# A change to a kernel

A Trainium2 kernel in raw Bass. Each change is traced through the code before it is run; then its result is given, and at the end why.

## The inputs

From the reference program:

~~~python
D_MODEL = 1024
BATCH = 1
SEQ = 256
DEPTH = 1
MLA_HEADS = 8
MLA_NOPE = 64
MLA_ROPE = 32
MLA_V = 64
MLA_QK = MLA_NOPE + MLA_ROPE
MLA_Q_RANK = 256
MLA_KV_RANK = 128
RET_HEADS = 4
RET_DK = 64
RET_DV = 128
CHUNK = 128
Q_BLOCK = 128
D_FF = 4 * D_MODEL
ROPE_BASE = 10000.0
EPS = 1e-5
MLA_WIDTH = MLA_HEADS * MLA_V
RET_WIDTH = RET_HEADS * RET_DV
MIX_WIDTH = MLA_WIDTH + RET_WIDTH
ALPHA = (2.0 * DEPTH) ** 0.25
BETA = (8.0 * DEPTH) ** -0.25
IN_SPLITS = (MLA_Q_RANK, MLA_KV_RANK, MLA_ROPE,
             RET_HEADS * RET_DK, RET_HEADS * RET_DK, RET_WIDTH, RET_WIDTH)
IN_WIDTH = sum(IN_SPLITS)
IN_OFFSETS = tuple(int(v) for v in np.cumsum(IN_SPLITS)[:-1])
N_META = 16
DN_HEADS = 4
DN_HEAD_DIM = 128
DN_WIDTH = DN_HEADS * DN_HEAD_DIM
DN_CONV = 4
DN_CHUNK = 64
SB_HEADS = 8
SB_HEAD_DIM = 64
SB_WIDTH = SB_HEADS * SB_HEAD_DIM
SB_BLOCK = 128
N_BRANCH = 2
IN_COLS = 4 * DN_WIDTH + 2 * DN_HEADS + 3 * SB_WIDTH + N_BRANCH * D_MODEL
COL_DN_V0 = 2 * DN_WIDTH
def setup_inputs(seed=0):
    out = dict(first_inputs(seed))
    for name, value in second_inputs(seed + 1).items():
        if name != "x":
            out[name + "_2"] = value
    return out
def setup_inputs(seed=0):
    import zlib
    import numpy as np
    out = dict(_drawn_inputs(seed))
    spreads = {}
    factors = {'b_ada': 5.507,
     'mla_q_norm': 8.0,
     'w_uq': 5.159,
     'mla_kv_norm': 8.0,
     'ret_gn_g': 8.0,
     'ret_gn_b': 33.669,
     'ln2_b': 2.765,
     'meta_tokens_2': 4.302,
     'b_gate_2': 8.0,
     'dn_a_log_2': 4.862,
     'dn_norm_g_2': 8.0,
     'ln1_b_2': 2.687,
     'router_group_b_2': 28.537,
     'router_expert_b_2': 32.023,
     'ln2_b_2': 2.852}
    for name, (base, spread) in spreads.items():
        noise = np.random.default_rng([zlib.crc32(name.encode()), seed]).standard_normal(out[name].shape)
        drawn = base * np.exp(spread * noise) if base else spread * noise
        out[name] = __import__('jax').numpy.asarray(drawn.astype(out[name].dtype))
    for name, factor in factors.items():
        out[name] = (out[name] * factor).astype(out[name].dtype)
    return out
~~~

## The kernel

This version passes the check below. Parts that the changes do not touch are left out, as marked.

~~~python
from collections import namedtuple
from contextlib import ExitStack
import numpy as np
import concourse.bass as bass
from concourse import mybir
ALU = mybir.AluOpType
ACT = mybir.ActivationFunctionType
AX = mybir.AxisListType.X
F32 = mybir.dt.float32
I32 = mybir.dt.int32
P = 128
DM = 1024
KD = DM // P
T = 2
NT = T * P
EPS = 1e-5
ALPHA = 2.0 ** 0.25
# ... lines 18 to 21 left out
RH, RDK, RDV = 4, 64, 128
# ... lines 23 to 42 left out
AT = chunk_plan()
FIXED = 6
BIG = 6
RANKED = NE - FIXED
# ... lines 47 to 62 left out
assert expert_plan() == AT["end"]
# ... lines 64 to 66 left out
    k = e - FIXED
    return k + BIG if k < RANKED - BIG else k - (RANKED - BIG)
PROJ = ((0, 416), (416, 928), (928, 1440), (1440, 1952))
# ... lines 70 to 76 stand in the diff
def _cols():
    n = 0
    for name, k in (("g0", 8), ("b0", 8), ("g1", 8), ("b1", 8), ("ge", 8), ("be", 8), ("g3", 8), ("b3", 8),
                    ("b_ada", 48), ("qg", 2), ("kvg", 1), ("conv", 48), ("b_gate", 16), ("c", 8)):
        COLS[name] = (n, k)
        n += k
    COLS["end"] = (n, 0)
_cols()
CONST = {}
def _consts():
    n = 0
    for name, k in (("ident", P), ("sbmul", P), ("ones", P), ("causal", P), ("decay", RH * P), ("xi", 2 * P), ("zeta", RH),
                    ("inv", RDK // 2), ("ucum", P), ("strict", P), ("m16", P), ("off16", P), ("causT", P),
                    ("sbadd", P), ("ntri", P), ("neg", 1), ("tie", 8), ("iota", 3 * P), ("tid", T), ("code", NE), ("tier", NE - 6), ("rank", NE - 6), ("order", NE - 6), ("gstart", 12), ("eye32", 32), ("num", 2)):
        CONST[name] = (n, k)
        n += k
    CONST["end"] = (n, 0)
_consts()
LN_ROWS = ("ln0", "ln1", "ln2", "emb", "ln3", "ln4")
def const_array():
# ... lines 97 to 106 left out
    sc = RDK ** -0.5
# ... lines 108 to 130 left out
    order = np.zeros(RANKED)
    for e in range(FIXED, NE):
        order[rank_at(e)] = e - FIXED
    put("order", order[None, :])
# ... lines 135 to 137 left out
def build(nc, IN, out):
    ctx = ExitStack()
    with ctx:
        def sb(name, shape, dt=F32):
            return ctx.enter_context(nc.sbuf_tensor(name, shape, dt))
# ... lines 143 to 149 stand in the diff
            ba_mm ba_ev sq nsq nr nrmd side_ev br_mm mg mgd z1 zc afv zl zk zm za zw zo zov lg_mm cmb
            cT cTv cB_mm cB_ev eg eu hid d_mm gains_v rt_x in_rt ug gains E01 ex01 kvn_tr kv_ev
            gram ab rd_mm rd_v rd_a u_mm uv landed8 s_mm sv vn_mm vn_v o_mm o_v os orv on on_tr
            mod_ev flag sel xg xgv sct yv yh idx hrow xr0 landed9 perm entries
            """.split()
        S = namedtuple("Semaphores", names)(*[ctx.enter_context(nc.semaphore("s_" + n)) for n in names])
        landed = [S.landed0, S.landed1, S.landed2, S.landed3, S.landed4, S.landed5, S.landed6, S.landed7,
                  S.landed8, S.landed9]
        psum = ctx.enter_context(nc.psum_tensor("psum", [P, 8, 512], F32))
        ring = sb("ring", [P, RING, CH])
        cst = sb("cst", [P, CONST["end"][0]])
        col = sb("col", [P, COLS["end"][0]])
        rowB = sb("rowB", [P, 2, 2, DM])
        gnB = sb("gnB", [P, 2, RH * RDV])
        X = sb("X", [P, T, DM])
        hT = sb("hT", [P, KD, L2])
# ... lines 166 to 172 left out
        def V(name, a=0, b=None):
            o, k = COLS[name]
            return col[:, o + a:o + (k if b is None else b)]
# ... lines 176 to 185 left out
        mv = small[:, 24:28].rearrange("p (t s) -> p t s", s=2)
# ... lines 187 to 193 left out
        diag = small[:, 208:336].rearrange("p (m j) -> p m j", m=4)
        A1 = small[:, 56:64]
        B1 = small[:, 64:72]
# ... lines 197 to 199 left out
        gst = small[:, 128:128 + 48].rearrange("p (n s) -> p n s", s=6)
# ... lines 201 to 214 left out
        mixT = arena(10752, KD, NT)
# ... lines 216 to 219 left out
        qnT = arena(13568, 2, NT)
        kvnT = arena(14080, NT)
# ... lines 222 to 233 left out
        gtB = arena(5632, 2, DM)
# ... lines 235 to 269 left out
        cdc = sm2[:, 220:236].rearrange("p (n c) -> p n c", c=2)
        oss = sm2[:, 236:244]
        orn = sm2[:, 244:252]
        dnG = sm2[:, 252:380]
# ... lines 274 to 279 stand in the diff
            return t + 1 if i == 1 else 2 * i + t
        def xn_count(i, t):
            return 6 + 2 * t + i - 4 if i in (3, 4) else 2 * (i - 1) + t + 1
        def tr_count(i, t):
            return 2 * (i - 1) + t + 1
# ... lines 285 to 311 left out
        def group_wait(eng, g):
            if ends_chunk(g):
                eng.wait_ge(S.used, GROUPS[g][0] + 1)
            else:
                eng.wait_ge(S.g2_mm, EARLY + sum(not ends_chunk(n) for n in range(g + 1)))
        def tok(t):
            return slice(0, META) if t == 2 else slice(META + t * P, META + (t + 1) * P)
# ... lines 319 to 347 left out
        def side_wait(eng, i):
            if i == 0:
                eng.wait_ge(S.g2_mm, EARLY)
            elif i % 4 == 3:
                eng.wait_ge(S.used, AT["dn_z"] + i // 4 + 1)
            else:
                eng.wait_ge(S.g2_mm, side_before + 3 * (i // 4) + i % 4 + 1)
        def pe_side(pe, mm, i):
            n = AT["dn_z"] + i // 4
            if i % 4 == 0:
                landed_wait(pe, n)
# ... lines 359 to 370 left out
            last.then_inc(S.used if i % 4 == 3 else S.g2_mm, 1)
# ... lines 372 to 379 left out
        def pe_second(pe, mm, transposes, out_proj, keep_warm):
            tr = nc.tensor.transpose
            transposes(4, 0, 1)
            landed_wait(pe, AT["sb_qkv"] + 2)
# ... lines 384 to 391 left out
            pe.wait_ge(S.hT, 4)
# ... lines 393 to 396 left out
            for g, (n, m, form) in enumerate(GROUPS):
                if g == 0 or ends_chunk(g - 1):
                    landed_wait(pe, n)
# ... lines 400 to 415 left out
                last.then_inc(S.used if ends_chunk(g) else S.g2_mm, 1)
# ... lines 417 to 647 left out
            def branch(i, m, o, src):
# ... lines 649 to 651 left out
                last.then_inc(S.br_mm if m < KD - 1 else S.used, 1)
            def delta_branch(m):
                if m == 0:
                    landed_wait(pe, AT["branch"])
# ... lines 656 to 686 left out
            landed_wait(pe, AT["branch"] + 1)
# ... lines 688 to 691 left out
        def act_second(act, link, ln_sqrt, act_hT):
            sc = nc.scalar
            act.wait_ge(S.g2_mm, 1)
            sc.copy(sbv[:, 0, :], b_(6)).then_inc(S.g2_ev, 1)
# ... lines 696 to 700 left out
            sc.activation(t2, t4, ACT.Exp, scale=-1.0).then_inc(S.ex01, 1)
# ... lines 702 to 719 left out
            for g in range(len(GROUPS)):
                evac(g)
                if g >= 3 and g - 3 < 12:
                    act.wait_ge(S.conv, g - 2)
                    sc.activation(cv[:, g - 3, :], cv[:, g - 3, :], ACT.Silu).then_inc(S.cvs, 1)
                if g == 14:
                    act.wait_ge(S.cvs, 8)
                    sc.activation(sqr[:, :, :], cv[:, 0:8, :], ACT.Square).then_inc(S.sq, 1)
# ... lines 728 to 740 left out
            sc.activation(kdN, kdN, ACT.Exp).then_inc(S.ex01, 1)
# ... lines 742 to 754 left out
            sc.copy(M2[0:META, 1024:1088], psum[0:META, 5, 0:64]).then_inc(S.rd_a, 1)
# ... lines 756 to 765 left out
            sc.copy(M3[:, 0:1024], psum[:, 3:5, :].rearrange("p a b -> p (a b)")).then_inc(S.rd_a, 1)
# ... lines 767 to 769 left out
            def log_keep(g):
# ... lines 771 to 775 left out
                for j in range(5):
                    x = lk[4 * g + j] if j < 4 else lkm[g]
                    sc.activation(x, x, ACT.Ln, bias=1.0).then_inc(S.zl, 1)
            def weights(g):
                act.wait_ge(S.za, 5 * g + 1)
                sc.activation(lkm[g], psum[:, 4, 0:NT], ACT.Exp).then_inc(S.zw, 1)
                for j in range(4):
                    act.wait_ge(S.zk, 4 * g + j + 1)
                    sc.activation(lk[4 * g + j], zk_at(4 * g + j), ACT.Exp).then_inc(S.zw, 1)
            log_keep(0)
            act.wait_ge(S.os, 1)
            sc.activation(orn, oss, ACT.Sqrt, bias=epsk, scale=1.0 / DD).then_inc(S.os, 1)
# ... lines 788 to 790 left out
            for t in range(T):
                ln_sqrt(5, t)
                act.wait_ge(S.xn_tr, tr_count(4, t))
# ... lines 794 to 796 left out
                last.then_inc(S.hT if t else S.hT0, 1)
            act_experts(act, link, ln_sqrt)
        def dve_second(dve, v, link, chain, residual, normalise, to_hT, proj_wait):
# ... lines 800 to 937 left out
            diag = lambda a: a.rearrange("p (n w) -> p n w", w=P)[:, 0:3:2, :]
# ... lines 939 to 1097 left out
        ORDER_AT, RANKS_AT = 3 * NE + 32, 4 * NE + 32
# ... lines 1099 to 1119 left out
        first = arena(6688, T, P)
# ... lines 1121 to 1179 left out
        def pe_gathered(pe, mm, keep_warm, last_gains):
# ... lines 1181 to 1259 left out
            def down(p, halves=(0, 1)):
# ... lines 1261 to 1268 left out
                for half in halves:
                    if p == NP - 1:
                        landed_wait(pe, DOWN[group[2 * half]])
                    for f in range(2):
                        for i, e in enumerate(group):
# ... lines 1274 to 1276 left out
                            if half == 1 and f == 1 and e % 2:
                                last.then_inc(S.used, 1)
# ... lines 1279 to 1300 left out
        def pe_dense(pe, mm):
# ... lines 1302 to 1306 left out
            def down(s):
                e = TURNS[s]
                n = DOWN[e]
                landed_wait(pe, n)
                if e in GROUPS_E[-1]:
                    landed_wait(pe, n + 1 if e in GROUPS_E[-1][:2] else n - 1)
# ... lines 1313 to 1319 left out
                last.then_inc(S.used if e % 2 else S.d_mm, 1)
            def gate_up(s):
                e = TURNS[s]
                n = GATE[e]
                landed_wait(pe, n)
                if n == LAST_GATES[0]:
                    landed_wait(pe, LAST_GATES[1])
# ... lines 1327 to 1337 left out
                last.then_inc(S.used, 1)
# ... lines 1339 to 1367 left out
        def act_gathered(act):
# ... lines 1369 to 1372 left out
            for p in range(NP):
                act.wait_ge(S.used, GATE[GROUPS_E[p][-1]] + 1)
# ... lines 1375 to 1379 left out
                if p < NP - 1:
                    act.wait_ge(S.used, DOWN[GROUPS_E[p][-1]] + 1)
# ... lines 1382 to 1390 left out
        def act_dense(act):
            act.wait_ge(S.hrow, 32)
            for s, e in enumerate(TURNS):
# ... lines 1394 to 1397 left out
                act.wait_ge(S.used, GATE[e] + 1)
# ... lines 1399 to 1401 left out
        def dve_experts(dve, v, link, chain, residual, normalise):
# ... lines 1403 to 1463 left out
            v.tensor_tensor(first, firsts[:, :, 0, :], firsts[:, :, 1, :], ALU.add).then_inc(S.cmb, 1)
# ... lines 1465 to 1467 left out
            order = psum[0:1, 5, ORDER_AT:ORDER_AT + RANKED]
            link(v.tensor_tensor(low[0:1, :], C("order")[0:1, :], order, ALU.subtract))
            v.scalar_tensor_tensor(perm[0:1, :], low[0:1, :], crowd[0:1, :], order, ALU.mult, ALU.add).then_inc(S.perm, 1)
# ... lines 1471 to 1494 left out
            def mean_and_gain(t):
                link(half_stats(t, 1))
                v.bn_aggr(mv[:, t, :], stat[:, t, :, :].rearrange("p n s -> p (n s)")).then_inc(S.ln_v, 1)
                dve.wait_ge(S.ln_v, ln_count(6, t))
# ... lines 1499 to 1527 left out
        def dve_gathered(dve, v, residual, choice_weights):
# ... lines 1529 to 1586 left out
            for p in range(NP):
# ... lines 1588 to 1594 left out
                if p >= 2:
                    dve.wait_ge(S.used, DOWN[GROUPS_E[p - 2][-1]] + 1)
# ... lines 1597 to 1604 left out
                dve.wait_ge(S.used, DOWN[GROUPS_E[p][-1]] + 1)
# ... lines 1606 to 1643 left out
        def pool_dense(pool):
            for s in range(NE):
                pool.wait_ge(S.eu, s + 1)
                pool.wait_ge(S.cB_ev, s + 1)
                if s >= 4:
                    if s % 2:
                        pool.wait_ge(S.used, DOWN[TURNS[s - 4]] + 1)
# ... lines 1651 to 1668 left out
        def ring_at(n):
            assert slots[n] < WHOLE
            return ring[:, slots[n], :] if slots[n] < RING else extra_slot[slots[n] - RING]
# ... lines 1672 to 1693 left out
        def landed_wait(eng, n):
            eng.wait_ge(landed[slots[n]], sum(16 * transfers(m) for m in range(n + 1) if slots[m] == slots[n]))
        @block.sync
        def _(sp):
            sp.dma_start(X[:, :, :], IN["x"].rearrange("(t p) d -> p t d", p=P)).then_inc(S.in_x, 16)
            sp.dma_start(C("ident"), IN["consts"][:, 0:P]).then_inc(S.in_cst, 16)
            sp.dma_start(crow, IN["c_row"]).then_inc(S.in_cst, 16)
            sp.dma_start(col[:, :], IN["cols"]).then_inc(S.in_col, 16)
# ... lines 1702 to 1706 left out
            def pieces():
                a, b = PIECED
                first_gate, second_gate = expert(gate_of[a]), expert(gate_of[b])
                for i, (lo, hi) in enumerate(SLOT_PIECES):
                    if i < 2:
                        sp.wait_ge(S.d_mm, i + 1)
                    else:
                        sp.wait_ge(S.used, AT["experts"] + 2)
# ... lines 1715 to 1732 left out
            for n in LOADS:
# ... lines 1734 to 1740 left out
                if earlier:
                    sp.wait_ge(S.used, earlier[-1] + 1)
# ... lines 1743 to 1769 left out
            for n in range(2 * T):
                t, f = n // 2, slice(n % 2 * 512, (n % 2 + 1) * 512)
                sp.wait_ge(S.xn, 10 + n + 1)
                sp.dma_start(out[t * P:(t + 1) * P, f], X[:, t, f]).then_inc(S.out_done, 16)
            sp.wait_ge(S.out_done, 16 * 2 * T)
        @block.gpsimd
        def _(pool):
            chain = [0]
            def link(ins):
                chain[0] += 1
                ins.then_inc(S.pool, 1)
                pool.wait_ge(S.pool, chain[0])
# ... lines 1782 to 1784 left out
            landed_wait(pool, AT["head"])
            pool.dma_start(cst[:, P:], IN["consts"][:, P:]).then_inc(S.in_pos, 16)
            def affine(i, count):
                buf = i % 2
                pool.wait_ge((S.in_row0, S.in_row1)[buf], 16 * (i // 2 + 1))
                pool.wait_ge(S.xn_tr, tr_count(count, 1))
# ... lines 1791 to 1793 left out
                nc.gpsimd.tensor_tensor(X[:, :, :], X[:, :, :], b, ALU.add).then_inc(S.affine, 1)
            pool.wait_ge(S.used, 5)
# ... lines 1796 to 1837 left out
        def _(pe):
            mm = nc.tensor.matmul
            def keep_warm(bank, count, width=512):
                for _ in range(count):
                    mm(psum[:, bank, 0:width], C("ident"), C("neg").broadcast_to([P, width]),
                       start=True, stop=True)
            def transposes(i, first=0, end=T):
# ... lines 1845 to 1851 stand in the diff
                    for k in range(KD):
                        last = nc.tensor.transpose(psum[:, 2 * t + k // 4, (k % 4) * P:(k % 4 + 1) * P],
                                                   X[:, t, k * P:(k + 1) * P], C("ident"))
                    last.then_inc(S.xn_tr, 1)
            def out_proj(name, src, norm, pairs):
                for half in range(2):
                    landed_wait(pe, AT[name] + half)
                for t in range(T):
                    for half in range(2):
                        if t == 1 and half == 1:
                            transposes(norm, 0, 1)
                        w = ring_at(AT[name] + half).rearrange("p (k n) -> p k n", k=KD)
                        for k in range(KD):
                            if t == 0 and half == 0 and k % 2 == 0:
                                pe.wait_ge(pairs, k // 2 + 1)
# ... lines 1867 to 1882 stand in the diff
                          start=True, stop=True)
            last.then_inc(S.cb_mm, 1)
            transposes(1)
            def proj(k, c, t):
                a, b = PROJ[c]
                return mm(psum[:, 2 * c + t, 0:b - a], hT[:, k, tok(t)], ring_at(AT["head"] + k)[:, 2048 + a:2048 + b],
                          start=(k == 0), stop=(k == KD - 1))
            TAIL = 6
            for k in range(TAIL):
                landed_wait(pe, AT["head"] + k)
                pe.wait_ge(S.hk, k + 1)
# ... lines 1894 to 1896 left out
                last.then_inc(S.used, 1)
            def proj_tail(c):
                for t in range(T):
                    for k in range(TAIL, KD):
                        if c == PROJ_ORDER[0] and t == 0:
                            landed_wait(pe, AT["head"] + k)
                        pe.wait_ge(S.hk, k + 1)
                        last = proj(k, c, t)
                        if c == PROJ_ORDER[-1] and t == 1:
                            last.then_inc(S.used, 1)
# ... lines 1907 to 1918 left out
            pe.wait_ge(S.qn, 1)
# ... lines 1920 to 1923 left out
            last.then_inc(S.qn_tr, 1)
# ... lines 1925 to 1931 left out
            for t in range(T):
                for h in range(RH):
                    r = slice(64 * (h % 2), 64 * (h % 2) + 64)
# ... lines 1935 to 1939 left out
            pe.wait_ge(S.pj_ev_v, 3)
            for h in range(RH):
                r = slice(64 * (h % 2), 64 * (h % 2) + 64)
# ... lines 1943 to 1949 stand in the diff
                    pe.wait_ge(S.meta_h, 1)
                if i == 3:
                    pe.wait_ge(S.pj_ev_v, 4)
                for k in range(2):
                    last = mm(psum[:, UQ_BANK[i], 0:384], qnT[:, k, t * P:(t + 1) * P],
                              wuq[:, k, half * 384:(half + 1) * 384], start=(k == 0), stop=(k == 1))
                last.then_inc(S.uq_mm, 1)
            for i in range(4):
# ... lines 1958 to 1961 left out
                else:
                    pe.wait_ge(S.kn_ev, i - 1)
# ... lines 1964 to 1967 left out
                last.then_inc(S.knope, 1)
# ... lines 1969 to 1983 left out
            for t in range(T):
                last = mm(b_(t), kvnT[:, t * P:(t + 1) * P], wukv[:, 512:1024], start=True, stop=True)
                last.then_inc(S.knope, 1)
            pe.wait_ge(S.rot, 1)
            pe.wait_ge(S.uq_ev, 4)
            pe.wait_ge(S.kn_ev, 5)
# ... lines 1990 to 1994 left out
            last.then_inc(S.rot_tr, 1)
            pe.wait_ge(S.kn_ev, 6)
            ada(4)
            pe.wait_ge(S.rotT_v, 1)
            pe.wait_ge(S.rotT_a, 1)
            for part in range(2):
# ... lines 2001 to 2003 left out
                last.then_inc(S.sc, 1)
# ... lines 2005 to 2008 left out
            last.then_inc(S.sc, 1)
# ... lines 2010 to 2014 left out
            for part in range(2):
                pe.wait_ge(S.sm, part + 1)
# ... lines 2017 to 2023 left out
            pe.wait_ge(S.sm, 3)
# ... lines 2025 to 2035 left out
            ada(9)
            for h in range(MH):
                r = slice(64 * (h % 2), 64 * (h % 2) + 64)
# ... lines 2039 to 2044 left out
            def gate_rows(i, first, bank):
                pe.wait_ge(S.mod2, i + 1)
                for k in range(KD):
                    last = mm(psum[:, bank + k // 4, (k % 4) * P:(k % 4 + 1) * P],
                              modc[:, first + k:first + k + 1].broadcast_to([P, P]), C("ident"), start=True, stop=True)
                last.then_inc(S.gt_mm, 1)
# ... lines 2051 to 2070 stand in the diff
                if m == 0:
                    landed_wait(pe, n)
# ... lines 2073 to 2081 stand in the diff
                landed_wait(pe, n)
                pe.wait_ge(S.ff_st, j + 1)
                w = ring_at(n).rearrange("p (m n) -> p m n", m=4)
                a = [fTr[:, (2 * j + k) % 16, :] for k in range(2)]
# ... lines 2086 to 2088 left out
                for i in products:
                    lhsT, rhs = {1: (a[0][:, 0:P], b[0][:, 0:512]), 2: (a[1][:, 0:P], b[1][:, 0:512]),
                                 3: (S4, b[1][:, 512:DM]), 4: (a[1][:, P:NT], T4),
                                 5: (S1, T1), 6: (S2, T2), 7: (S3, T3)}[i]
                    last = mm(b_(i), lhsT, rhs, start=(j == 0), stop=(j == FT // 2 - 1))
                    if j == FT // 2 - 1:
                        last.then_inc(S.yh, 1)
# ... lines 2096 to 2100 left out
            pe.wait_ge(S.gtB, 2)
            for c in range(1, 8):
# ... lines 2103 to 2110 left out
                ff2(2 * c - 1, (2, 3)).then_inc(S.used, 1)
# ... lines 2112 to 2114 left out
            for i in (7, 4):
                for j in range(8, 16):
                    last = ff2(j, (i,))
                    if i == 7 and j == 8:
                        last.then_inc(S.used, 1)
            pe_second(pe, mm, transposes, out_proj, keep_warm)
        @block.scalar
        def _(act):
            chain = [0]
            def link(ins):
                chain[0] += 1
                ins.then_inc(S.act, 1)
                act.wait_ge(S.act, chain[0])
            def ln_sqrt(i, t):
                act.wait_ge(S.ln_v, ln_count(i, t))
                nc.scalar.activation(sd[:, t:t + 1], mv[:, t, 1:2], ACT.Sqrt, bias=epsc).then_inc(S.ln_s, 1)
            def features(i, t, ks, A1, B1):
                act.wait_ge(S.xn_tr, tr_count(i, t))
                for k in ks:
                    last = nc.scalar.activation(hT[:, k, tok(t)],
                                                psum[:, 2 * t + k // 4, (k % 4) * P:(k % 4 + 1) * P],
                                                ACT.Identity, bias=B1[:, k:k + 1], scale=A1[:, k:k + 1])
                return last
            def act_hT(i, A1=A1, B1=B1):
                features(i, 0, range(KD), A1, B1)
                features(i, 1, range(4, KD), A1, B1).then_inc(S.hT, 1)
# ... lines 2141 to 2145 left out
            nc.scalar.activation(csil, V("c"), ACT.Silu).then_inc(S.silu_c, 1)
            for t in range(T):
                act.wait_ge(S.xn_tr, tr_count(1, t))
# ... lines 2149 to 2152 left out
            def modulate(k):
                act.wait_ge(S.mod1, k + 1)
                nc.scalar.activation(hT[:, k, META:L2], hT[:, k, META:L2], ACT.Identity, bias=B1[:, k:k + 1],
                                     scale=A1[:, k:k + 1]).then_inc(S.hk, 1)
# ... lines 2157 to 2159 left out
            nc.scalar.activation(sd[0:META, 0:1], mv[0:META, 0, 1:2], ACT.Sqrt, bias=epsc[0:META]).then_inc(S.meta_s, 1)
# ... lines 2161 to 2177 left out
            nc.scalar.activation(rq[:, 2:4], ssq[:, 2:4], ACT.Sqrt, bias=epsc, scale=1.0 / KVR).then_inc(S.rms_sq, 1)
# ... lines 2179 to 2188 left out
            act.wait_ge(S.used, AT["head"] + KD)
# ... lines 2190 to 2194 left out
            for i, (t, half) in enumerate(((0, 0), (0, 1), (1, 0), (1, 1))):
                act.wait_ge(S.uq_mm, i + 1)
                nc.scalar.copy(qnat4[:, t, 4 * half:4 * half + 4, :],
                               psum[:, UQ_BANK[i], 0:384].rearrange("p (h d) -> p h d", d=QK)).then_inc(S.uq_ev, 1)
            for i in range(4):
                act.wait_ge(S.knope, i + 1)
                nc.scalar.copy(kT[0:64, 2 * i:2 * i + 2, :], psum[0:64, KN_BANK[i % 2], :]).then_inc(S.kn_ev, 1)
            for t in range(T):
                act.wait_ge(S.knope, 5 + t)
                nc.scalar.copy(vN[:, t, :], b_(t)).then_inc(S.kn_ev, 1)
            act.wait_ge(S.ln_v, 3)
            nc.scalar.activation(gsd, gmv[:, :, 1], ACT.Sqrt, bias=epsc).then_inc(S.ln_s, 1)
            act.wait_ge(S.rot_tr, 1)
            nc.scalar.copy(kT[64:QK, :, :], psum[64:QK, 0:1, 0:NT].broadcast_to([32, MH, NT]))
            nc.scalar.copy(qT[0:QK, 6:8, :], psum[0:QK, 7, :].rearrange("p (a b) -> p a b", a=2))\
                .then_inc(S.rotT_a, 1)
# ... lines 2211 to 2217 left out
            for i, (buf, first, n) in enumerate(((Sb, 8, 0), (Sb, 8, 4), (S0, 0, 0))):
                act.wait_ge(S.nm, i + 1)
                for h in range(n, n + 4 if i < 2 else MH):
                    last = nc.scalar.activation(buf[:, h, :], buf[:, h, :], ACT.Exp,
                                                bias=nmax[:, first + h:first + h + 1],
                                                accum_out=rsum[:, first + h:first + h + 1])
                last.then_inc(S.ex, 1)
# ... lines 2225 to 2227 left out
            nc.scalar.copy(mixT[:, 4:8, :], psum[:, 2:4, :].rearrange("p a b -> p (a b)")).then_inc(S.g_ev, 1)
            act.wait_ge(S.pv_mm, 1)
            nc.scalar.copy(mixT[:, 0:2, :], b_(6)).then_inc(S.mix_ev, 1)
# ... lines 2231 to 2238 stand in the diff
                else:
                    c = f // 4
                    act.wait_ge(S.used, AT["ffn"] + (0 if c == 0 else 2 * c - 1) + 1)
# ... lines 2242 to 2244 left out
                if f == 3:
                    act.wait_ge(S.gt_mm, 2)
                    nc.scalar.copy(gtB[:, 1, :], psum[:, 4:6, :].rearrange("p a b -> p (a b)")).then_inc(S.gtB, 1)
            ln_sqrt(3, 0)
            ln_sqrt(4, 0)
            features(3, 0, range(4), V("ge"), V("be")).then_inc(S.hT0, 1)
            ln_sqrt(3, 1)
            features(3, 0, range(4, KD), V("ge"), V("be")).then_inc(S.hT0, 1)
            ln_sqrt(4, 1)
            features(3, 1, range(4, KD), V("ge"), V("be")).then_inc(S.hT, 1)
            act_second(act, link, ln_sqrt, act_hT)
        @block.vector
        def _(dve):
            chain = [0]
            def link(ins):
                chain[0] += 1
                ins.then_inc(S.dve, 1)
                dve.wait_ge(S.dve, chain[0])
            v = nc.vector
            def moments(i, t):
# ... lines 2265 to 2267 left out
                v.bn_aggr(mv[:, t, :], stat[:, t, :, :].rearrange("p n s -> p (n s)")).then_inc(S.ln_v, 1)
            def normalise(i, t, rows=None):
                dve.wait_ge(S.ln_s, ln_count(i, t))
                link(v.reciprocal(rstd[:, t:t + 1], sd[:, t:t + 1]))
                if rows is None:
                    v.tensor_scalar(X[:, t, :], X[:, t, :], mv[:, t, 0:1], rstd[:, t:t + 1],
                                    ALU.subtract, ALU.mult).then_inc(S.xn, 1)
                else:
                    link(v.scalar_tensor_tensor(X[:, t, :], X[:, t, :], mv[:, t, 0:1], rows[:, 0, :],
                                                ALU.subtract, ALU.mult))
                    v.scalar_tensor_tensor(X[:, t, :], X[:, t, :], rstd[:, t:t + 1], rows[:, 1, :],
                                           ALU.mult, ALU.add).then_inc(S.xn, 1)
            def to_hT(i, A1=A1, B1=B1):
                dve.wait_ge(S.xn_tr, tr_count(i, 1))
                for k in range(4):
                    last = v.tensor_scalar(hT[:, k, tok(1)], psum[:, 2, k * P:(k + 1) * P],
                                           A1[:, k:k + 1], B1[:, k:k + 1], ALU.mult, ALU.add)
                last.then_inc(S.hT, 1)
# ... lines 2286 to 2291 left out
            def modulation(k):
                n = AT["head"] + k
                landed_wait(dve, n)
# ... lines 2295 to 2302 left out
                v.tensor_tensor(B1[:, k:k + 1], B1[:, k:k + 1], modc[:, k:k + 1], ALU.add).then_inc(S.mod1, 1)
# ... lines 2304 to 2312 left out
            v.bn_aggr(mv[0:META, 0, :], stat[0:META, 0, :, :].rearrange("p n s -> p (n s)")).then_inc(S.meta_v, 1)
# ... lines 2314 to 2338 left out
            v.tensor_scalar(red, red, pi, -pi, ALU.min, ALU.max).then_inc(S.meta_v, 1)
            for k in range(3, KD):
                modulation(k)
            def take(c):
# ... lines 2343 to 2349 stand in the diff
            dst = [pj, rqk, rv, rg]
            def proj_out(i):
                c = PROJ_ORDER[i]
                dve.wait_ge(S.pj_mm, 2 * i + 1)
# ... lines 2354 to 2356 left out
            dve.wait_ge(S.rms_sq, 1)
# ... lines 2358 to 2362 left out
            last.then_inc(S.qn, 1)
            proj_out(2)
            v.memset(qnat4[:, :, 8, 0:64], 0.0)
            v.tensor_copy(qnat4[:, :, 8, 64:QK], pj[:, :, 384:416])
# ... lines 2367 to 2373 stand in the diff
                last = v.tensor_tensor(rsT[:, 4 * t:4 * t + 4, :].rearrange("p (t a) b -> p t (a b)", t=T),
                                       b_(2 + t).rearrange("p (t w) -> p t w", t=T),
                                       C("decay", 256 * t, 256 * t + 256).unsqueeze(1).broadcast_to([P, T, 256]),
                                       ALU.mult)
# ... lines 2378 to 2380 left out
            rotary(v, link, qnat4[:, :, :, 64:QK], 9, 16, 2, scr[:, 14336:14624], scr[:, 18432:18720]).then_inc(S.rot, 1)
            for par in range(2):
                dve.wait_ge(S.ro_mm, par + 1)
                for n in range(4):
                    last = v.bn_stats(gst[:, 4 * par + n, :], psum[:, 2 + par, n * P:(n + 1) * P])
            link(last)
            for i in range(8):
                last = v.bn_aggr(gmv[:, i, :], gst[:, i, :])
            last.then_inc(S.ln_v, 1)
            dve.wait_ge(S.rot_tr, 1)
# ... lines 2391 to 2393 left out
            last.then_inc(S.rotT_v, 1)
# ... lines 2395 to 2401 left out
            for part in range(2):
                heads = slice(4 * part, 4 * part + 4)
                dve.wait_ge(S.sc, part + 1)
# ... lines 2405 to 2411 left out
                v.tensor_scalar(nmax[:, 8 + 4 * part:12 + 4 * part], nmax[:, 8 + 4 * part:12 + 4 * part], -1.0, None,
                                ALU.mult).then_inc(S.nm, 1)
            dve.wait_ge(S.sc, 3)
# ... lines 2415 to 2419 left out
            v.tensor_scalar(nmax[:, 0:8], nmax[:, 0:8], -1.0, None, ALU.mult).then_inc(S.nm, 1)
            def normal(i, buf, heads, cols, w):
                dve.wait_ge(S.ex, i)
                link(v.reciprocal(rinv[:, cols], rsum[:, cols]))
                n = cols.stop - cols.start
                v.tensor_tensor(buf[:, heads, :], buf[:, heads, :], rinv[:, cols].unsqueeze(2).broadcast_to([P, n, w]),
                                ALU.mult).then_inc(S.sm, 1)
            take(5)
            dve.wait_ge(S.mod_ev, 2)
            v.tensor_tensor(modc[:, 16:24], modc[:, 16:24], V("b_ada", 16, 24), ALU.add).then_inc(S.mod2, 1)
# ... lines 2430 to 2440 left out
            v.tensor_copy(mixT[:, 2:4, :], b_(7).rearrange("p (a b) -> p a b", a=2)).then_inc(S.mix_ev, 1)
# ... lines 2442 to 2448 left out
            def residual(t, gate, y_wait, alpha=ALPHA):
                for half in range(2):
                    y_wait(t, half)
                    f = slice(half * 512, (half + 1) * 512)
                    y = b_(4 + 2 * t + half)
                    if gate is not None:
                        link(v.tensor_tensor(Sb2[:, t, f], y, gtB[:, gate, f], ALU.mult))
                        y = Sb2[:, t, f]
                    link(v.scalar_tensor_tensor(X[:, t, f], X[:, t, f], alpha, y, ALU.mult, ALU.add))
                    last = v.bn_stats(stat[:, t, half, :], X[:, t, f])
                link(last)
                v.bn_aggr(mv[:, t, :], stat[:, t, :, :].rearrange("p n s -> p (n s)")).then_inc(S.ln_v, 1)
            def proj_wait(name, count):
                def wait(t, half):
                    if t == 0:
                        dve.wait_ge(S.yh, count + half)
                    else:
                        dve.wait_ge(S.used, AT[name] + half + 1)
                return wait
# ... lines 2468 to 2477 stand in the diff
            v.tensor_tensor(modc[:, 40:48], modc[:, 40:48], V("b_ada", 40, 48), ALU.add).then_inc(S.mod2, 1)
            def weight_sums(j):
                if j % 2 == 0:
                    landed_wait(dve, ff2_chunk(j // 2))
                if j >= 2:
                    dve.wait_ge(S.y2_mm, j - 1)
                w = ring_at(ff2_chunk(j // 2)).rearrange("p (m h n) -> p m h n", m=4, h=2)
# ... lines 2485 to 2503 left out
            dve.wait_ge(S.gtB, 2)
# ... lines 2505 to 2513 left out
            def ffn_moments(t):
                v.bn_aggr(mv[:, t, :], stat[:, t, :, :].rearrange("p n s -> p (n s)")).then_inc(S.ln_v, 1)
# ... lines 2516 to 2519 left out
            dve.wait_ge(S.yh, 3)
            link(v.tensor_copy(p1s, b_(1)))
            dve.wait_ge(S.yh, 4)
            link(v.tensor_tensor(u2s, p1s, b_(6), ALU.add))
            dve.wait_ge(S.yh, 5)
            link(v.tensor_tensor(vs, u2s, b_(5), ALU.add))
            dve.wait_ge(S.yh, 6)
            ffn_out(0, 1, vs, 3)
            dve.wait_ge(S.yh, 7)
# ... lines 2529 to 2531 left out
            dve.wait_ge(S.yh, 8)
# ... lines 2533 to 2535 left out
            dve.wait_ge(S.yh, 9)
# ... lines 2537 to 2541 left out
            dve_second(dve, v, link, chain, residual, normalise, to_hT, proj_wait)
def lay_out(i):
# ... lines 2544 to 2551 left out
    ada = i["w_ada"][0]
# ... lines 2553 to 2592 left out
    cols = np.zeros((P, COLS["end"][0]), f)
# ... lines 2594 to 2631 left out
~~~

## The check

Each version is built for the chip and then run in the instruction-level simulator with its race detector on. The run must end, and the outputs must be finite and agree with the reference within bounds. A version can fail by a data race, a semaphore race, a deadlock, NaN or inf, wrong values, a read of memory that it has not written, or a refusal by the build. The simulator fills memory that was never written with NaN and refuses most reads of bytes that still belong to an earlier tile.

## Change 1, to the kernel above

~~~diff
--- before.py
+++ after.py
@@ -70,7 +70,7 @@
 PROJ_ORDER = (1, 0, 2, 3)
 UQ_BANK = (0, 1, 5, 6)
 KN_BANK = (7, 4)
-ADA_BANK = {4: 1, 5: 2, 6: 3, 7: 2, 8: 3, 9: 0, 10: 4, 11: 5}
+ADA_BANK = {4: 1, 5: 2, 6: 3, 7: 2, 8: 3, 9: 0, 10: 5, 11: 6}
 def ada_chunk(c):
     return AT["ada_rest"] + c - 4 if c < 10 else AT["ada_last"] + c - 10
 COLS = {}
@@ -143,7 +143,7 @@
         names = """
             landed7 landed6 landed5 landed0 landed1 landed2 landed3 landed4 used in_x in_cst in_col in_row0 in_row1
             in_pos in_mla hT0 silu_c xn xn_tr affine hT mod1 mod2 pj_mm pj_ev_a pj_ev_v
-            rms_sq qn qn_tr qnT uq_mm rot rot_tr rotT_a rotT_v knope kn_ev sc sm ex nm
+            rms_sq qn qn_tr y_read uq_mm rot rot_tr rotT_a rotT_v knope kn_ev sc sm ex nm
             p_tr p_ev pv_mm mix_ev rqk_tr rqkT rs_mm sT ret rg_mm rS uq_ev cb_mm ro_mm
             ro_n rg_s gated g_ev gnb gt_mm gtB ff_mm ff_rl ff_sq ff_st y2_mm out_done dve act pool
             ln_s ln_v in_meta meta_v meta_s meta_n hk meta_h in_dn g2_mm g2_ev conv cvs
@@ -274,6 +274,8 @@
         baT = arena(17892, L2)[0:8]
         epsq, epsk = sm2[:, 380:381], sm2[:, 381:382]
         b_ = lambda n: psum[:, n, :]
+        def ada_out(c, r=slice(0, P)):
+            return psum[r, ADA_BANK[c], 0:P].rearrange("p (m j) -> p m j", m=4)
         def ln_count(i, t):
             if i in (3, 4):
                 return 6 + 2 * t + i - 3
@@ -1845,7 +1847,8 @@
                 for t in range(first, end):
                     if i == 2 and t == 1:
                         ada(10)
-                        ada(11)
+                        pe.wait_ge(S.y_read, 1)
+                        ada(11, 0, 5)
                     elif i not in (1, 4) and t == 1:
                         keep_warm(4, 3)
                     pe.wait_ge(S.xn, xn_count(i, t))
@@ -1867,16 +1870,18 @@
                             last = mm(b_(4 + 2 * t + half), src[:, k, t * P:(t + 1) * P], w[:, k, :],
                                       start=(k == 0), stop=(k == KD - 1))
                         last.then_inc(S.yh if t == 0 else S.used, 1)
-            def ada(c):
+            def ada(c, first=0, end=KD):
                 n = ada_chunk(c)
-                landed_wait(pe, n)
+                if first == 0:
+                    landed_wait(pe, n)
                 w = ring_at(n).rearrange("p (k m q j) -> p k q m j", k=KD, m=4, q=4)
-                for k in range(KD):
+                for k in range(first, end):
                     for q in range(4):
-                        last = mm(psum[32 * q:32 * q + 32, ADA_BANK[c], 0:P].rearrange("p (m j) -> p m j", m=4),
+                        last = mm(ada_out(c, slice(32 * q, 32 * q + 32)),
                                   csil[:, k:k + 1].broadcast_to([P, 32]), w[:, k, q],
                                   start=(k == 0), stop=(k == KD - 1))
-                last.then_inc(S.used, 1)
+                if end == KD:
+                    last.then_inc(S.used, 1)
             pe.wait_ge(S.in_cst, 32)
             for half in range(2):
                 last = mm(b_(4 + half), C("ident")[0:1, 0:1].broadcast_to([1, P]), crow[:, half * 512:(half + 1) * 512],
@@ -1943,7 +1948,7 @@
                 last = mm(psum[r, 4, (h // 2) * P:(h // 2 + 1) * P], rkz[:, h, :],
                           rv[:, 0, h * P:(h + 1) * P], start=True, stop=True)
             last.then_inc(S.rg_mm, 1)
-            pe.wait_ge(S.qnT, 1)
+            pe.wait_ge(S.qn, 2)
             pe.wait_ge(S.in_mla, 48)
             for i, (t, half) in enumerate(((0, 0), (0, 1), (1, 0), (1, 1))):
                 if i == 2:
@@ -2051,20 +2056,22 @@
             for half in range(2):
                 landed_wait(pe, AT["w_out"] + half)
             pe.wait_ge(S.g_ev, 1)
-            for t in range(T):
-                for half in range(2):
-                    w = ring_at(AT["w_out"] + half).rearrange("p (k n) -> p k n", k=KD)
-                    for k in (4, 5, 6, 7, 0, 1, 2, 3):
-                        if k == 0 and t == 0 and half == 0:
-                            pe.wait_ge(S.mix_ev, 2)
-                        last = mm(b_(4 + 2 * t + half), mixT[:, k, t * P:(t + 1) * P], w[:, k, :],
-                                  start=(k == 4), stop=(k == 3))
-                    last.then_inc(S.yh if t == 0 else S.used, 1)
-                if t == 0:
-                    gate_rows(0, 16, 2)
-            transposes(2)
-            keep_warm(6, 2)
-            pe.wait_ge(S.hT, 2)
+            def w_out(t, half, o, cols=slice(0, 512)):
+                w = ring_at(AT["w_out"] + half).rearrange("p (k n) -> p k n", k=KD)
+                for k in (4, 5, 6, 7, 0, 1, 2, 3):
+                    if k == 0 and t == 0 and half == 0:
+                        pe.wait_ge(S.mix_ev, 2)
+                    last = mm(o, mixT[:, k, t * P:(t + 1) * P], w[:, k, cols], start=(k == 4), stop=(k == 3))
+                return last
+            w_out(0, 0, b_(4)).then_inc(S.yh, 1)
+            w_out(0, 1, b_(5)).then_inc(S.yh, 1)
+            gate_rows(0, 16, 2)
+            w_out(1, 0, b_(6)).then_inc(S.used, 1)
+            w_out(1, 1, psum[:, 7, 0:256], slice(0, 256))
+            transposes(2, 0, 1)
+            w_out(1, 1, psum[:, 4, 0:256], slice(256, 512)).then_inc(S.used, 1)
+            transposes(2, 1)
+            ada(11, 5)
             def ff1(f):
                 c, m = f // 4, f % 4
                 n = AT["ffn"] + (0 if c == 0 else 2 * c - 1)
@@ -2073,9 +2080,14 @@
                 if f >= 4:
                     pe.wait_ge(S.ff_rl, 1 if f == 4 else f)
                 w = ring_at(n).rearrange("p (k n) -> p k n", k=KD)
-                for k in range(KD):
+                order = (0, 4, 5, 1, 2, 3, 6, 7) if f == 0 else range(KD)
+                for k in order:
+                    if f == 0 and k in (0, 1):
+                        pe.wait_ge(S.hT, k + 1)
+                    if f == 0 and k >= 4:
+                        pe.wait_ge(S.hk, KD + k - 3)
                     last = mm(psum[:, f if f < 4 else 0, 0:NT], w[:, k, m * P:(m + 1) * P], hT[:, k, META:L2],
-                              start=(k == 0), stop=(k == KD - 1))
+                              start=(k == order[0]), stop=(k == order[-1]))
                 last.then_inc(S.used if m == 3 else S.ff_mm, 1)
             def ff2(j, products):
                 n = ff2_chunk(j // 2)
@@ -2231,8 +2243,10 @@
             act.wait_ge(S.gt_mm, 1)
             nc.scalar.copy(gtB[:, 0, :], psum[:, 2:4, :].rearrange("p a b -> p (a b)")).then_inc(S.gtB, 1)
             ln_sqrt(2, 0)
+            features(2, 0, range(KD), A1, B1)
             ln_sqrt(2, 1)
-            act_hT(2)
+            for k in range(4, KD):
+                features(2, 1, range(k, k + 1), A1, B1).then_inc(S.hk, 1)
             for f in range(FT):
                 if f % 4 < 3:
                     act.wait_ge(S.ff_mm, 3 * (f // 4) + f % 4 + 1)
@@ -2343,7 +2357,7 @@
                 dve.wait_ge(S.used, ada_chunk(c) + 1)
                 if c > 4:
                     dve.wait_ge(S.mod_ev, c - 4)
-                link(v.tensor_tensor(diag, psum[:, ADA_BANK[c], 0:P].rearrange("p (m j) -> p m j", m=4),
+                link(v.tensor_tensor(diag, ada_out(c),
                                      C("eye32").unsqueeze(1).broadcast_to([P, 4, 32]), ALU.mult))
                 last = v.tensor_reduce(modc[:, 4 * c:4 * c + 4], diag, AX, ALU.add)
                 last.then_inc(S.mod_ev, 1)
@@ -2367,7 +2381,7 @@
             dve.wait_ge(S.qn_tr, 1)
             for k in range(2):
                 v.tensor_scalar(qnT[:, k, :], psum[:, 0, k * NT:(k + 1) * NT], V("qg", k, k + 1), None, ALU.mult)
-            v.tensor_scalar(kvnT, psum[:, 1, 0:NT], V("kvg"), None, ALU.mult).then_inc(S.qnT, 1)
+            v.tensor_scalar(kvnT, psum[:, 1, 0:NT], V("kvg"), None, ALU.mult).then_inc(S.qn, 1)
             proj_out(3)
             dve.wait_ge(S.rs_mm, 1)
             for t in range(T):
@@ -2468,10 +2482,28 @@
             Sb2 = arena(14000, T, DM)
             dve.wait_ge(S.gtB, 1)
             dve.wait_ge(S.affine, 1)
-            for t in range(T):
-                residual(t, 0, proj_wait("w_out", 1))
-                normalise(2, t)
-            to_hT(2)
+            residual(0, 0, proj_wait("w_out", 1))
+            normalise(2, 0)
+            def residual_part(y, f):
+                link(v.tensor_tensor(Sb2[:, 1, f], y, gtB[:, 0, f], ALU.mult))
+                link(v.scalar_tensor_tensor(X[:, 1, f], X[:, 1, f], ALPHA, Sb2[:, 1, f], ALU.mult, ALU.add))
+                for n in range(f.start // 256, f.stop // 256):
+                    last = v.bn_stats(gst[:, n, :], X[:, 1, n * 256:(n + 1) * 256])
+                return last
+            dve.wait_ge(S.used, AT["w_out"] + 1)
+            residual_part(b_(6), slice(0, 512)).then_inc(S.y_read, 1)
+            dve.wait_ge(S.xn_tr, tr_count(2, 0))
+            residual_part(psum[:, 7, 0:256], slice(512, 768))
+            dve.wait_ge(S.used, AT["w_out"] + 2)
+            link(residual_part(psum[:, 4, 0:256], slice(768, DM)))
+            v.bn_aggr(mv[:, 1, :], gst[:, 0:4, :].rearrange("p n s -> p (n s)")).then_inc(S.ln_v, 1)
+            normalise(2, 1)
+            dve.wait_ge(S.xn_tr, tr_count(2, 1))
+            for k in range(4):
+                last = v.tensor_scalar(hT[:, k, tok(1)], psum[:, 2, k * P:(k + 1) * P], A1[:, k:k + 1], B1[:, k:k + 1],
+                                       ALU.mult, ALU.add)
+                if k in (0, 3):
+                    last.then_inc(S.hT, 1)
             take(10)
             take(11)
             dve.wait_ge(S.mod_ev, 8)
~~~

### Trace

1. Hunks in order, no judgement.
- `ADA_BANK`: chunk 10 moves from bank 4 to 5, chunk 11 from bank 5 to 6.
- Names: `qnT` is replaced by `y_read`; the semaphore count is unchanged.
- `ada_out(c, r)`: helper over `psum[r, ADA_BANK[c], 0:P]`.
- `transposes(2)`, t=1: `ada(10)`, a wait on `y_read`, then `ada(11, 0, 5)`.
- `ada(c, first, end)`: a partial k range; `used` rises only if `end == KD`.
- PE wait `qnT >= 1` becomes `qn >= 2`.
- `w_out` (1,1) is split: columns 0:256 to bank 7, 256:512 to bank 4, with `transposes(2, 0, 1)` between; `keep_warm(6, 2)` and `hT >= 2` go; `ada(11, 5)` is added.
- `ff1(0)`: k order 0,4,5,1,2,3,6,7, waits on `hT` and `hk`.
- ACT: `features(2, 0)` moves before `ln_sqrt(2, 1)`; four `hk` increments.
- DVE: `take` through `ada_out`; `qn` increment; t=1 residual in three parts through `gst`; `hT` increments at k=0 and 3.

2. Does `qn >= 2` cover `qnT` and `kvnT`? DVE increments `qn` once at `last.then_inc(S.qn, 1)` and once on the `kvnT` op, which follows both `qnT` ops on the same strict FIFO. Between them DVE waits `qn_tr`, which PE raises after `qn >= 1`. Both increments are DVE's in order, so 2 can only mean the second. Closed.

3. PE banks around `w_out`. (0,0) goes to bank 4, (0,1) to 5, `gate_rows` to 2 and 3, (1,0) to 6, the first half of (1,1) to 7. Banks 6 and 7 were evacuated by ACT (`mixT[:, 0:2]`) and DVE (`mixT[:, 2:4]`); `mix_ev >= 2` stands in (0,0), ahead of them. `transposes(2, 0, 1)` waits `xn_count(2, 0)` = 3, given by DVE after `residual(0)` has read banks 4 and 5. Only then does (1,1) overwrite bank 4 columns 0:256, and only after t=0 does `ada(10)` touch bank 5. Both are ordered.

4. May DVE read bank 7 before `used` counts it? It waits `xn_tr >= tr_count(2, 0)` = 3. The transposes raising 3 follow the bank 7 matmuls, and the Trainium skill's TensorE page states that matmuls start and complete in program order. PE is then on bank 4, which DVE reads after `used >= AT["w_out"] + 2`. No shared bank. The column slices `w[:, k, 0:256]` and `256:512` match X columns 512:768 and 768:1024. Each output restarts at k=4 and ends at k=3. Closed.

5. `y_read`. DVE waits `used >= AT["w_out"] + 1` from (1,0), reads bank 6 in `tensor_tensor`, links it, updates X, and the second `bn_stats` raises `y_read`. PE waits for it before writing bank 6 in `ada(11, 0, 5)`. DVE needs nothing from PE past (1,0) for this, so no cycle. Bank 6 is safe.

6. Does the split accumulation of chunk 11 survive? k=0 starts each quadrant q, k=1..4 add, transposes t=1 write banks 2 and 3 only, then k=5,6,7 add with `start` false. A start clears bits in its own bank and quadrants, so bank 6 keeps its bits. `landed_wait` is done at `first == 0`; the slot is not released, since `used` rises at k=7 alone. `used` order stays w_out, w_out+1, chunk 10, chunk 11, as DVE's `take(10)`, `take(11)` expect.

7. DVE statistics. Part one: f=0:512 gives n=0,1. Part two gives n=2, part three n=3. Every record covers 256 elements, so equal counts enter `bn_aggr` over 24 values. `gst` is 8 by 6 and its last reader was DVE's own `bn_aggr` into `gmv`. The last `bn_stats` is linked before the aggregation. `ln_v`: two from norm 1, one from the group norm, `residual(0)` gives 4, this gives 5; `ln_count(2, 1)` = 5. One PSUM input per `tensor_tensor`; X is linked before its reads. Whether another live value aliases `small[:, 128:176]` is in lines left out.

8. ACT. `features(2, 0)` needs `xn_tr >= 3`, which needs `xn` from `normalise(2, 0)`, which needs `ln_sqrt(2, 0)`, already issued. Then `ln_sqrt(2, 1)` waits 5. DVE gets to 5 through PE's second half of (1,1), which does not wait on ACT. No cycle. The moved read of `A1`, `B1`: those writes must precede `ln_v` 4. The lines making them are left out, but nothing in the printed DVE text after `residual(0, ...)` and before `take(10)` writes them, so they lie ahead of it on the DVE queue.

9. `ff1(0)`, counts. `hT` before norm 2 is 0, since the old wait for 2 was met by one ACT and one DVE increment. Now DVE gives 1 at k=0 and 2 at k=3. PE order: k=0 waits `hT` 1; k=4 waits `hk` 8+4-3 = 9; k=5 waits 10; k=1 waits `hT` 2, covering 2 and 3; k=6 waits 11; k=7 waits 12. `modulate` gave 8 for eight ks, and ACT gives four more. Norm 3 brings `hT` to 4 as `pe_second` waits. Start is at 0, stop at 7; for f>0 `range(KD)` gives the same ends.

10. Does `hT >= 1` cover the t=0 half of `hT[:, 0, ...]`, which ACT wrote with no increment? `features(2, 0)` precedes `ln_sqrt(2, 1)` on ACT's strict FIFO; its `ln_s` gates DVE's `normalise(2, 1)`, whose `xn` gates PE's `transposes(2, 1)`. So the writes, and ACT's reads of banks 0 and 1, are before `ff1(0)` writes bank 0. `ff1(2)` writes bank 2 after `hT` 2, `ff1(3)` bank 3 after `hk` 12. ACT reads bank 3 and DVE bank 2 in the t=1 evacuation. Ordered.

11. Later use of banks 5 and 6. `take(10)` reads bank 5, `take(11)` bank 6, followed by the second `mod2` increment. The gate rows feeding `gtB[:, 1]` write banks 4 and 5 behind `mod2 >= 2`. Printed ff2 loops stand behind `gtB >= 2`, which also lies after `take(11)`. Lines 2096 to 2100 are left out; a filler matmul there on bank 6 would matter, but none is printed. The removed `keep_warm(6, 2)` was the printed one that would have met chunk 11's bank.

12. Removed `hT >= 2`: replaced inside `ff1(0)`. Pool's affine on X waits `xn_tr` for t=1, after DVE has finished X for this norm. `Sb2` keeps its arena place and ACT's ffn writes start only after `ff1(0)`.

13. Weighing. No printed line gives a fault. The riskiest new access is chunk 11's accumulation into bank 6 while DVE may still read the residual there; `pe.wait_ge(S.y_read, 1)` closes it. Next is the t=0 feature read under a DVE-only semaphore, closed through `ln_s` and `xn`. Residual doubt rests on hidden bank 6 use and `gst` aliasing. The version is forecast to pass.

Verdict before the run: it passes the check (chance of passing: 87 in 100).

### Result

The version passed the check. It also gave the right result on a Trainium2 chip.

## Why change 1 passed

A near version failed with a data race:

~~~text
PsumBankConflict: PSUM bank conflict (core 0): DVE READ(psum) and the earlier PE WRITE(psum) both use PSUM bank 5, partitions 0-31, and nothing orders them: the earlier instruction is PE instruction #553 and engine DVE is only synchronized with PE instructions through #544.
Prior Instruction I-2065 :  PE Matmult out=[dt.float32@psum_set+2688:[[4096, 32], [1, 128]]] in=[dt.float32@ring_set+11776:[[20480, 128], [128, 4], [1, 32]], dt.float32@small_set+39:[[336, 128], [0, 32]]] start_tensor_calc=False stop_tensor_calc=True tile_size=(128, 32) tile_position=(0, 0) 
[cut]
~~~

From that version to this one (the hunks that bear on the fault; 2 others are left out):

~~~diff
--- before.py
+++ after.py
@@ -71,6 +71,5 @@
 UQ_BANK = (0, 1, 5, 6)
 KN_BANK = (7, 4)
-ADA_BANK = {4: 1, 5: 2, 6: 3, 7: 2, 8: 3, 9: 0, 10: 5, 11: 5}
-ADA_COL = {11: 128}
+ADA_BANK = {4: 1, 5: 2, 6: 3, 7: 2, 8: 3, 9: 0, 10: 5, 11: 6}
 def ada_chunk(c):
     return AT["ada_rest"] + c - 4 if c < 10 else AT["ada_last"] + c - 10
@@ -145,5 +144,5 @@
             landed7 landed6 landed5 landed0 landed1 landed2 landed3 landed4 used in_x in_cst in_col in_row0 in_row1
             in_pos in_mla hT0 silu_c xn xn_tr affine hT mod1 mod2 pj_mm pj_ev_a pj_ev_v
-            rms_sq qn qn_tr qnT uq_mm rot rot_tr rotT_a rotT_v knope kn_ev sc sm ex nm
+            rms_sq qn qn_tr y_read uq_mm rot rot_tr rotT_a rotT_v knope kn_ev sc sm ex nm
             p_tr p_ev pv_mm mix_ev rqk_tr rqkT rs_mm sT ret rg_mm rS uq_ev cb_mm ro_mm
             ro_n rg_s gated g_ev gnb gt_mm gtB ff_mm ff_rl ff_sq ff_st y2_mm out_done dve act pool
@@ -277,6 +276,5 @@
         b_ = lambda n: psum[:, n, :]
         def ada_out(c, r=slice(0, P)):
-            o = ADA_COL.get(c, 0)
-            return psum[r, ADA_BANK[c], o:o + P].rearrange("p (m j) -> p m j", m=4)
+            return psum[r, ADA_BANK[c], 0:P].rearrange("p (m j) -> p m j", m=4)
         def ln_count(i, t):
             if i in (3, 4):
@@ -1850,4 +1848,5 @@
                     if i == 2 and t == 1:
                         ada(10)
+                        pe.wait_ge(S.y_read, 1)
                         ada(11, 0, 5)
                     elif i not in (1, 4) and t == 1:
@@ -2493,5 +2492,5 @@
                 return last
             dve.wait_ge(S.used, AT["w_out"] + 1)
-            residual_part(b_(6), slice(0, 512))
+            residual_part(b_(6), slice(0, 512)).then_inc(S.y_read, 1)
             dve.wait_ge(S.xn_tr, tr_count(2, 0))
             residual_part(psum[:, 7, 0:256], slice(512, 768))
~~~

It could most easily have broken where PE finishes chunk 11 with `ada(11, 5)` while DVE runs `take(10)`. DVE's wait for chunk 10's `used` can be met before those last matmuls run. `ADA_BANK` now has `10: 5, 11: 6`, so the DVE read and the PE writes use different banks.

The near version had `11: 5` and `ADA_COL = {11: 128}`. The message's PE output starts at 2688 = 5·512 + 128, which is chunk 11 in bank 5. `ada(11, 5)` has 3·4 = 12 matmuls. DVE is synchronized through #544, likely the last t=1 transpose. #553 is then the ninth matmul: k=7, q=0, which fits partitions 0-31, start False and stop True. The DVE read is likely the `diag` product of `take(10)`. Separate columns do not help. The PSUM page of the Trainium skill says that two engines must stay apart by bank × quadrant, and the message applies such a rule.

Bank 6 brings its own hazard: `residual_part(b_(6), slice(0, 512))` reads it. `.then_inc(S.y_read, 1)` and `pe.wait_ge(S.y_read, 1)` order that read before `ada(11, 0, 5)`. Removing only that pair is not run.

The trace in hindsight. The forecast was right. Step 5 soundly closes the bank 6 reuse, and step 6 the split accumulation. Step 11 gives the two `take` banks but never sets `take(10)` beside the unfinished `ada(11, 5)`, the overlap that broke the near version. The reasons are therefore incomplete.

Step 8 is false in "which does not wait on ACT". The second half of (1,1) stands behind `transposes(2, 0, 1)`, whose `xn` 3 needs ACT's `ln_sqrt(2, 0)`. That was issued earlier, so there is still no cycle.

The counts `ln_v` 5, `xn_tr` 3, `hk` 9 to 12 and `hT` 4 recount correctly. Steps 7, 8 and 11 partly rested on left-out lines; the pass shows no failure from `gst` aliasing, `A1`/`B1` order or hidden bank 6 use.

To carry over. When a PSUM accumulation is split so that its tail runs beside another engine's read, compare banks and quadrants rather than columns. If the accumulator moves to another bank, find that bank's last reader and the wait that orders it.
